# A change to a kernel

A Trainium2 kernel in raw Bass for eight cores. Each change is traced through the code before it is run; then its result is given, and at the end why.

## The inputs

From the reference program:

~~~python
D_MODEL = 2048
BATCH = 32
SEQ = 256
DEPTH = 1
DEC_BATCH = 2
DEC_SEQ = 1024
PAST_LEN = 256
GRID_W = 64
D_SSM = 1024
SSM_CH = 16
SSM_GROUPS = D_SSM // SSM_CH
SSM_STATE = 64
N_HEADS = 8
N_KV_HEADS = 2
HEAD_DIM = 128
Q_PER_KV = N_HEADS // N_KV_HEADS
D_ATTN = N_HEADS * HEAD_DIM
D_KV = N_KV_HEADS * HEAD_DIM
WINDOW = 128
BLOCK = 128
D_FF = 5632
CONV_WIDTH = 3
ROPE_THETA = 10000.0
EPS = 1e-6
NEG_INF = -1e30
IN_COLS = D_SSM + D_ATTN + 2 * D_KV + 2 * D_MODEL
def setup_inputs(seed: int = 0) -> dict:
    key = jax.random.key(seed)
    ks = jax.random.split(key, 32)
    nrm = jax.random.normal
    f32 = jnp.float32
    L = DEPTH
    lam_im_base = math.pi * jnp.arange(SSM_STATE, dtype=f32)
    return {
        'x_prompt': nrm(ks[0], (BATCH, SEQ, D_MODEL), f32),
        'x_sample': nrm(ks[1], (DEC_BATCH, DEC_SEQ, D_MODEL), f32),
        'cache_k': nrm(ks[2], (DEC_BATCH, L, PAST_LEN, N_KV_HEADS, HEAD_DIM), f32),
        'cache_v': nrm(ks[3], (DEC_BATCH, L, PAST_LEN, N_KV_HEADS, HEAD_DIM), f32),
        'state_ssm_re': 0.1 * nrm(ks[4], (DEC_BATCH, L, 2, SSM_GROUPS, SSM_STATE), f32),
        'state_ssm_im': 0.1 * nrm(ks[5], (DEC_BATCH, L, 2, SSM_GROUPS, SSM_STATE), f32),
        'c': nrm(ks[6], (DEC_BATCH, D_MODEL), f32),
        'c_ctx': nrm(ks[7], (D_MODEL,), f32),
        'norm_mix_g': 1.0 + 0.01 * nrm(ks[8], (L, D_MODEL), f32),
        'norm_ffn_g': 1.0 + 0.01 * nrm(ks[9], (L, D_MODEL), f32),
        'w_mod': 0.5 * D_MODEL ** -0.5 * nrm(ks[10], (L, D_MODEL, 6 * D_MODEL), f32),
        'b_mod': 0.01 * nrm(ks[11], (L, 6 * D_MODEL), f32),
        'w_in': D_MODEL ** -0.5 * nrm(ks[12], (L, D_MODEL, IN_COLS), f32),
        'ssm_lambda_re': -0.5 + 0.01 * nrm(ks[13], (L, 2, SSM_GROUPS, SSM_STATE), f32),
        'ssm_lambda_im': lam_im_base + 0.01 * nrm(ks[14], (L, 2, SSM_GROUPS, SSM_STATE), f32),
        'ssm_log_dt': jax.random.uniform(ks[15], (L, 2, SSM_GROUPS), f32,
                                         minval=math.log(1e-3), maxval=math.log(1e-1)),
        'ssm_b_re': (2 * SSM_CH) ** -0.5 * nrm(ks[16], (L, 2, SSM_GROUPS, SSM_STATE, SSM_CH), f32),
        'ssm_b_im': (2 * SSM_CH) ** -0.5 * nrm(ks[17], (L, 2, SSM_GROUPS, SSM_STATE, SSM_CH), f32),
        'ssm_c_re': SSM_STATE ** -0.5 * nrm(ks[18], (L, 2, SSM_GROUPS, SSM_CH, SSM_STATE), f32),
        'ssm_c_im': SSM_STATE ** -0.5 * nrm(ks[19], (L, 2, SSM_GROUPS, SSM_CH, SSM_STATE), f32),
        'ssm_d': nrm(ks[20], (L, D_SSM), f32),
        'w_glu': D_SSM ** -0.5 * nrm(ks[21], (L, D_SSM, D_SSM), f32),
        'attn_sink': 0.5 * nrm(ks[22], (L, N_HEADS), f32),
        'w_ssm_o': D_SSM ** -0.5 * nrm(ks[23], (L, D_SSM, D_MODEL), f32),
        'w_attn_o': D_ATTN ** -0.5 * nrm(ks[24], (L, D_ATTN, D_MODEL), f32),
        'w_out': D_MODEL ** -0.5 * nrm(ks[25], (L, D_MODEL, D_MODEL), f32),
        'w_up': D_MODEL ** -0.5 * nrm(ks[26], (L, D_MODEL, 2 * D_FF), f32),
        'conv_w': CONV_WIDTH ** -0.5 * nrm(ks[27], (L, CONV_WIDTH, 2 * D_FF), f32),
        'conv_b': 0.01 * nrm(ks[28], (L, 2 * D_FF), f32),
        'w_down': D_FF ** -0.5 * nrm(ks[29], (L, D_FF, D_MODEL), f32),
        'final_norm_g': 1.0 + 0.01 * nrm(ks[30], (D_MODEL,), f32),
    }
~~~

## The kernel

This version passes the check below. Parts that the changes do not touch are left out, as marked.

~~~python
import math
import numpy as np
import concourse.bass as bass
import concourse.mybir as mybir
from concourse.bass_utils import run_bass_kernel_spmd
F32 = mybir.dt.float32
BF16 = mybir.dt.bfloat16
ACT = mybir.ActivationFunctionType
ALU = mybir.AluOpType
AX = mybir.AxisListType
NTOK = 1280
NJ = 160
TB = [(0, 480), (480, 480), (960, 320)]
TBF = [(0, 512), (512, 512), (1024, 256)]
D = 2048
DFF = 5632
GC = 8
NG = 64 // GC
SCALE = 128 ** -0.5
EPS = 1e-6
PI = math.pi
IN_SPECS = {
# ... lines 23 to 34 left out
OUT_SPECS = {"yT": (128, 16, NTOK), "kTo": (256, NTOK), "vTo": (256, NTOK), "hfin": (128, 2, 64, 5)}
# ... lines 36 to 42 left out
class Book:
# ... lines 44 to 54 left out
    def done(self, name, *keys, by=1):
        n = self.now[name] = self.now.get(name, 0) + by
        for k in keys:
            self.value[name, k] = n
        return self.sem(name), by
    def at(self, name, key):
        return self.sem(name), self.value.get((name, key), 1 if self.first else None)
class Banks:
    def __init__(self, book, psum, ids):
        self.book = book
        self.psum = psum
        self.ids = ids
        self.n = 0
        self.held = {}
    def take(self, e, name, key):
        i = self.ids[self.n % len(self.ids)]
        self.n += 1
        if i in self.held:
            e.wait_ge(*self.book.at(*self.held[i]))
# ... lines 74 to 79 stand in the diff
def emit(nc, value, place):
    book = Book(nc, value, place)
    done, at = book.done, book.at
    din = {k: nc.dram_tensor(k, list(s), F32, kind="ExternalInput").ap() for k, s in IN_SPECS.items()}
    dout = {k: nc.dram_tensor(k, list(s), F32, kind="ExternalOutput").ap() for k, s in OUT_SPECS.items()}
    def scr(name, shape, dt=F32):
        return nc.dram_tensor(name, list(shape), dt).ap()
# ... lines 87 to 90 left out
    x1_T = scr("x1_T", [2048, NTOK])
    x2_T = scr("x2_T", [2048, NTOK])
    slab_T = scr("slab_T", [2, NG, 128, NSLAB])
    base0 = (nc.sbuf_base + 31) // 32 * 32
    cur = [base0]
    def tile(name, n, dt=F32):
        t = nc.alloc_sbuf_tensor_at(name, [128, n], dt, offset=cur[0]).ap()
        cur[0] += (n * (4 if dt == F32 else 2) + 31) // 32 * 32
        assert cur[0] <= 229344, (name, cur[0])
        return t
    psum = nc.alloc_psum_tensor("psum", [128, 4096], F32).ap()
    psum_b = psum.bitcast(BF16)
    ring = Banks(book, psum, [4, 5, 6, 7])
    wring = Banks(book, psum, [0, 1, 2, 3])
    def bank(i):
        return psum[:, i * 512:(i + 1) * 512]
    def flat(name):
        src = din[name]
        if len(src.shape) == 3:
            return src.rearrange("p a b -> p (a b)")
        if len(src.shape) == 4:
            return src.rearrange("p a b c -> p (a b c)")
        return src
# ... lines 114 to 120 left out
    sgn = const("sgn", "sgn_f")
    ident_b = tile("ident_b", 128, BF16)
    ones_b = tile("ones_b", 128, BF16)
    psw_b = tile("psw_b", 128, BF16)
    scb = tile("scb", 32, BF16)
    modv = tile("modv", 192)
# ... lines 127 to 132 stand in the diff
    BASE = cur[0]
    scv = scb.rearrange("p (k c) -> p k c", c=2)
    modv3 = modv.rearrange("p (c t) -> p c t", t=2)
    a1v = a1.rearrange("p (k t) -> p k t", t=2)
    a2v = a2.rearrange("p (k t) -> p k t", t=2)
    gv = gvec.rearrange("p (a k) -> p a k", a=3)
    sh1 = modv3[:, 0:16, :]
    g1 = modv3[:, 32:48, :]
    sh2 = modv3[:, 48:64, :]
    g2 = modv3[:, 80:96, :]
# ... lines 143 to 146 left out
    def part_a(t):
        return ij(t)[:, :, 0:128]
    def part_b(t):
        return ij(t)[:, :, 128:NJ]
    worder = [("wmod", b) for b in range(16)] + [("wu", b) for b in range(4)]
    fills = []
    nmod = 16
    for i, (nm, b) in enumerate([("wqk", b) for b in range(6)] + [("wgs", b) for b in range(8)] + [("wga", b) for b in range(8)]):
        worder.append((nm, b))
        fills += [(nm, m, ti) for m in (2 * b, 2 * b + 1) for ti in range(3)]
        for _ in range(1 + i % 2 if i < 20 else 1):
            if nmod < 48:
                worder.append(("wmod", nmod))
                fills.append(("wmod", nmod, 0))
                nmod += 1
    assert nmod == 48
    n_mix = len(worder)
    worder += [("wglu", b) for b in range(2)]
    for b in range(4):
        worder += [("wso", b), ("wao", b)]
# ... lines 167 to 174 stand in the diff
    def wsem(nm, b):
        return "w%d" % (windex[nm, b] % NS)
    def pool_weights(e, lo, hi):
        for i in range(lo, hi):
            nm, b = worder[i]
            n = int(np.prod(IN_SPECS[nm][2:]))
            if i >= NS:
# ... lines 182 to 187 stand in the diff
        for who in ("pe", "act", "dve", "sp"):
            e.wait_ge(*at("stage_" + who, p))
    cur[0] = XM
    ssmb_t = tile("ssmb_f", 2048)
    pre = {nm: tile("pre_" + nm, 64) for nm in ("dt", "th", "mg", "c", "s", "inv", "nre", "nim", "fre", "fim", "ta", "tb", "tc")}
    for nm, n in (("pc", 9), ("ps", 9), ("rp", 9), ("rn", 8), ("Rc", 10), ("Rs", 10), ("t1", 16), ("t2", 16)):
        pre[nm] = tile("pre_" + nm, n * 64)
    assert cur[0] <= BASE
    cur[0] = BASE
# ... lines 197 to 199 left out
    for nm, n in (("Pc", 17), ("Ps", 17)):
# ... lines 201 to 215 left out
    cur[0] = BASE
# ... lines 217 to 244 left out
    zt_at = cur[0]
    zt = tile("zt", GC * NJ)
    cur[0] = zt_at
# ... lines 248 to 253 left out
    cur[0] = BASE + 2 * NTOK * 2
# ... lines 255 to 264 left out
    cv3 = const("cv", "cv_b", BF16).rearrange("p (t c) -> p t c", t=2)
    Pq = [tile("Pq%d" % i, NTOK) for i in range(2)]
    Qq = [tile("Qq%d" % i, NTOK) for i in range(2)]
    NP = 3
    pex = [tile("pex%d" % i, 656, BF16) for i in range(NP)]
    pT = [tile("pT%d" % i, 640, BF16) for i in range(NP)]
# ... lines 271 to 283 stand in the diff
    acc = {"a": tile("accA", NTOK), "b": tile("accB", NTOK)}
    edl = {"a": tile("edlA", NJ), "b": tile("edlB", NJ)}
    edr = {"a": tile("edrA", NJ), "b": tile("edrB", NJ)}
# ... lines 287 to 302 stand in the diff
            e.dma_start(out=t, in_=flat(nm)).then_inc(*done("const0", "all", by=16))
        for bi in range(4):
            e.dma_start(out=x3[:, :, bi * 320:(bi + 1) * 320], in_=din["xT"][:, :, bi * 320:(bi + 1) * 320]).then_inc(
                *done("ld_x0%d" % bi, "x", by=16))
            if bi == 1:
                e.dma_start(out=ssmb_t, in_=din["ssmb"][0].rearrange("p a n -> p (a n)")).then_inc(*done("ld_b", 0, by=16))
        for d in range(2):
            e.wait_ge(*at("pre_dve", (d, "end")))
            e.dma_start(out=slab_T[d].rearrange("q p n -> p q n"), in_=PS3).then_inc(*done("st_slab", d, by=16))
            if d == 0:
                e.dma_start(out=ssmb_t, in_=din["ssmb"][1].rearrange("p a n -> p (a n)")).then_inc(*done("ld_b", 1, by=16))
        e.wait_ge(*at("st_slab", 1))
    def pool_consts(e):
        e.dma_start(out=ident_b, in_=din["ident"]).then_inc(*done("const_b", "all", by=16))
        e.dma_start(out=psw_b, in_=din["psw"]).then_inc(*done("const_b", "all", by=16))
    psm = bank(0)
    def pe_mod_a(e, b):
        if b == 0:
            e.wait_ge(*at("scb", "all"))
        e.wait_ge(*at(wsem("wmod", b), ("wmod", b)))
        wv = weights("wmod", b, 16)
        for mi in range(2):
            ci = b * 2 + mi
            for k in range(16):
                mm = e.matmul(psm[:, ci * 2:ci * 2 + 2], lhsT=wv[:, k, mi * 128:(mi + 1) * 128], rhs=scv[:, k, :],
                              start=(k == 0), stop=(k == 15))
        mm.then_inc(*done("pe_lin", ("w", "wmod", b)))
    def pe_norm1(e, bi):
        if bi == 0:
            e.wait_ge(*at("ones", "all"))
        sq3 = sq_t.rearrange("p (k t) -> p k t", k=16)
        ps = ring.take(e, "n1_act", ("rt", bi))
        e.wait_ge(*at("n1_act", ("sq", bi)))
# ... lines 336 to 343 left out
    def act_norm1(e, bi):
# ... lines 345 to 347 left out
        e.activation(out=sq_t.rearrange("p (k t) -> p k t", k=16), in_=x3[:, :, bi * 320:(bi + 1) * 320], func=ACT.Square).then_inc(
            *done("n1_act", ("sq", bi)))
        e.wait_ge(*at("n1_pe", bi))
        if bi >= 1:
            e.wait_ge(*at("n1_dve", ("rstd", bi - 1)))
        e.activation(out=rt_t, in_=ring.of("n1_act", ("rt", bi))[:, :320], func=ACT.Sqrt, scale=1.0 / D, bias=EPS).then_inc(
            *done("n1_act", ("rt", bi)))
    def dve_norm1(e, bi):
        xb = x3[:, :, bi * 320:(bi + 1) * 320]
        e.wait_ge(*at("n1_act", ("rt", bi)))
        if bi >= 1:
            e.wait_ge(*at("n1_dve", ("xn", bi - 1)))
        e.reciprocal(out=rs_t, in_=rt_t).then_inc(*done("n1_dve", ("rstd", bi)))
# ... lines 361 to 380 left out
    def act_apply1(e):
        e.wait_ge(*at("gain", ("A", 1)))
        for k in range(1, 16, 2):
            for ci, part in ((0, part_a), (1, part_b)):
                e.activation(out=part(xm3[:, k, :]), in_=part(x3[:, k, :]), func=ACT.Identity, scale=a1v[:, k, ci:ci + 1],
                             bias=sh1[:, k, ci:ci + 1]).then_inc(*done("xm_act", k))
    def act_pre(e, d):
        S = pre
# ... lines 389 to 403 left out
        S = pre
# ... lines 405 to 478 left out
        for nm, by, sc, of_ in (("L7imS", rp, sg_p, ps_), ("LCreS", rn, sg_p, pc), ("LCim", rn, -1.0, ps_)):
# ... lines 480 to 504 left out
        e.reciprocal(out=S["inv"], in_=S["ta"]).then_inc(*s)
# ... lines 506 to 546 left out
    def pe_fills(e, n):
        for nm, m, ti in next_fills("pe", n):
            if nm == "wmod":
                ps = ring.take(e, "ev_act", (nm, m, ti))
                e.wait_ge(*at(wsem(nm, m), (nm, m)))
                wv = weights(nm, m, 16)
# ... lines 553 to 562 left out
            wv = weights(nm, b, 16)
            ps = ring.take(e, "ev_act", (nm, m, ti))
# ... lines 565 to 570 left out
    def act_fills(e, n):
        for nm, m, ti in next_fills("act", n):
            ps = ring.of("ev_act", (nm, m, ti))
            e.wait_ge(*at("pe_lin", (nm, m, ti)))
            if nm == "wmod":
                for mi in range(2):
                    ci = 2 * m + mi
# ... lines 578 to 584 left out
            if is_v(nm, m):
                to = vT3[:, m - 10, :].rearrange("p (j i) -> p i j", i=8)[:, t0 // NJ:(t0 + n_) // NJ, :]
# ... lines 587 to 589 left out
    def sp_fills(e, n):
        for nm, m, ti in next_fills("sp", n):
# ... lines 592 to 597 left out
            if nm == "wqk":
                if m < 10:
                    e.dma_start(out=qk_T[m * 128:(m + 1) * 128, t0:t0 + n_], in_=stage[i % NSG][:, :n_]).then_inc(*done(st, i, by=16))
                if m >= 8:
                    to = dout["kTo" if m < 10 else "vTo"]
# ... lines 603 to 607 left out
    def pe_u(e, m):
# ... lines 609 to 611 left out
        wv = weights("wu", b, 16)
        for ti, (t0, n_) in enumerate(TB):
            ps = ring.take(e, "ev_act", ("wu", m, ti))
# ... lines 615 to 623 left out
        for ti, (t0, n_) in enumerate(TB):
# ... lines 625 to 632 left out
    def sp_u_back(e, m):
        src = u_T[m * 128:(m + 1) * 128, :].rearrange("(g c) (s j) -> s c g j", g=GC, s=8)
# ... lines 635 to 646 left out
        for nm, t in CONST1:
# ... lines 648 to 720 left out
    def pe_swap(e, w, src, r):
        for q in range(2):
            ps = ring.take(e, "ss_act", ("sw" + w, r, q))
# ... lines 724 to 734 left out
    def pe_turn(e, w, src, r):
        for q in range(2):
            ps = ring.take(e, "ss_act", ("W" + w, r, q))
# ... lines 738 to 749 left out
    def pe_m(e, r):
        for q in range(2):
            ps = ring.take(e, "ss_dve", ("mask", r, q))
# ... lines 753 to 757 left out
    def pe_wu(e, r, t):
# ... lines 759 to 762 left out
        for w, src in (("st", Wst), ("sw", Wsw)):
            ps = wring.take(e, "ss_dve", ("WU" + w, r, t))
# ... lines 765 to 806 left out
    def pe_sel(e, r):
        gc, d = rounds[r]
        ps = ring.take(e, "ss_dve", ("sel", r))
# ... lines 810 to 822 left out
    def pe_y(e, gc, t):
        lo, hi = TRIO[t]
        r = 2 * gc
        ps = ring.take(e, "ss_act", ("y", gc, t))
# ... lines 827 to 850 left out
    def sp_z(e, gc):
        to = z_T[gc * 128:(gc + 1) * 128, :].rearrange("(g c) (i j) -> i c g j", g=GC, i=8)
# ... lines 853 to 990 left out
        for nm, t in (("ropeC", ropeC), ("ropeS", ropeS), ("sink", sink)):
# ... lines 992 to 1022 left out
    def dve_rope_sum(e, h):
# ... lines 1024 to 1026 left out
        if h < 8:
            to = qT3[:, h, :].rearrange("p (j i) -> p i j", i=8)
# ... lines 1029 to 1123 left out
        e.reciprocal(out=stat[t % 6][:, 2:3], in_=stat[t % 6][:, 1:2]).then_inc(*done("at_dve", ("rec", t)))
# ... lines 1125 to 1129 left out
    def dve_oT(e, t):
        h, qt = tiles[t]
        e.wait_ge(*at("at_pe", ("oT", t)))
        to = ij(osrc[:, h, :])[:, :, qt * 16:(qt + 1) * 16].rearrange("p i j -> p j i")
# ... lines 1134 to 1193 left out
    mtiles = [("mrg", m, ti) for m in range(16) for ti in range(3)]
    otiles = [("wout", m, ti) for m in range(16) for ti in range(3)]
    NG_ = len(gtiles)
    def pe_linear(e, nm, nblk, Kc, NB, src_k, evac):
        for b in range(nblk):
            e.wait_ge(*at(wsem(nm, b), (nm, b)))
            wv = weights(nm, b, Kc)
            for mi in range(NB // 128):
                m = b * (NB // 128) + mi
                for ti, (t0, n) in enumerate(TB):
                    ps = ring.take(e, evac, (nm, m, ti))
                    for k in range(Kc):
                        mm = e.matmul(ps[:, :n], lhsT=wv[:, k, mi * 128:(mi + 1) * 128], rhs=src_k(k)[:, t0:t0 + n],
                                      start=(k == 0), stop=(k == Kc - 1))
                    if mi == NB // 128 - 1 and ti == 2:
                        mm.then_inc(*done("pe_lin", (nm, m, ti), ("w", nm, b)))
                    else:
                        mm.then_inc(*done("pe_lin", (nm, m, ti)))
    def pe_merge(e):
        e.wait_ge(*at("ld_z", "all"))
        pe_linear(e, "wglu", 2, 8, 512, lambda k: zsrc[:, k, :], "ev_act")
        e.wait_ge(*at("glu", ("wglu", 7, 2)))
        for b in range(4):
            e.wait_ge(*at(wsem("wso", b), ("wso", b)))
            e.wait_ge(*at(wsem("wao", b), ("wao", b)))
            wS, wA = weights("wso", b, 8), weights("wao", b, 8)
            for mi in range(4):
                m = b * 4 + mi
                for ti, (t0, n) in enumerate(TB):
                    psA = ring.take(e, "ev_dve", ("mrgA", m, ti))
                    psB = ring.take(e, "ev_dve", ("mrgB", m, ti))
# ... lines 1225 to 1227 left out
                    mm.then_inc(*done("pe_lin", ("mrgA", m, ti)))
                    for k in range(8):
                        mm = e.matmul(psB[:, :n], lhsT=wA[:, k, mi * 128:(mi + 1) * 128], rhs=osrc[:, k, t0:t0 + n],
                                      start=(k == 0), stop=(k == 7))
                    if mi == 3 and ti == 2:
                        mm.then_inc(*done("pe_lin", ("mrgB", m, ti), ("w", "wso", b), ("w", "wao", b)))
                    else:
                        mm.then_inc(*done("pe_lin", ("mrgB", m, ti)))
        e.wait_ge(*at("mrg", ("mrg", 15, 2)))
# ... lines 1237 to 1243 stand in the diff
                e.wait_ge(*at("glu", gtiles[i - NST]))
            e.dma_start(out=aux[i % NST][:, :n], in_=z_T[m * 128:(m + 1) * 128, t0:t0 + n]).then_inc(*done(aux_slot(i), i, by=16))
        for j, (nm, m, ti) in enumerate(mtiles):
            t0, n = TB[ti]
            i = NG_ + 2 * j
            for w in range(2):
                if j < 3:
                    e.wait_ge(*at("glu", gtiles[i + w - NST]))
                else:
# ... lines 1253 to 1280 stand in the diff
            e.wait_ge(*at("pe_lin", key))
# ... lines 1282 to 1290 stand in the diff
            nm, m, ti = key
            t0, n = TB[ti]
            e.wait_ge(*at("ev_act", key))
            e.wait_ge(*at(aux_slot(i), i))
            e.tensor_tensor(out=z2src[:, m, t0:t0 + n], in0=stg[i % NST][:, :n], in1=aux[i % NST][:, :n], op=ALU.mult).then_inc(
                *done("glu", key))
        for j in range(len(mtiles) + 1):
            if j < len(mtiles):
                nm, m, ti = mtiles[j]
                t0, n = TB[ti]
                i = NG_ + 2 * j
                if j < 3:
                    e.wait_ge(*at("glu", gtiles[-1]))
                else:
                    e.wait_ge(*at("mrg", mtiles[j - 3]))
                for w, part in enumerate(("mrgA", "mrgB")):
                    e.wait_ge(*at("pe_lin", (part, m, ti)))
                    e.wait_ge(*at(aux_slot(i + w), i + w))
                    e.tensor_tensor(out=stg[(i + w) % NST][:, :n], in0=ring.of("ev_dve", (part, m, ti))[:, :n], in1=aux[(i + w) % NST][:, :n],
                                    op=ALU.mult).then_inc(*done("ev_dve", (part, m, ti)))
            if j >= 1:
                nm, m, ti = mtiles[j - 1]
                t0, n = TB[ti]
                i = NG_ + 2 * (j - 1)
# ... lines 1315 to 1407 stand in the diff
                                          rhs=xm2v[:, k, t0:t0 + n], start=(k == 0), stop=(k == 15))
                    if mi == 1:
                        mm.then_inc(*done("pe_lin", ("up", m, w), ("w", "wup" + w, b)))
                    else:
                        mm.then_inc(*done("pe_lin", ("up", m, w)))
    def act_up(e):
        e.wait_ge(*at("const7", "all"))
        for m in range(44):
            for w, base in (("a", 0), ("b", 2048)):
                cm = m if w == "a" else m + 44
                e.wait_ge(*at("pe_lin", ("up", m, w)))
                if m > 0:
                    e.wait_ge(*at("up_dve", ("act", m - 1)))
                e.activation(out=acc[w], in_=psum[:, base:base + NTOK], func=ACT.Identity, scale=convw[:, 1, cm:cm + 1],
                             bias=convb[:, cm:cm + 1]).then_inc(*done("up_act", ("c", m, w)))
            e.wait_ge(*at("up_dve", ("er", m, "a")))
            e.activation(out=acc["a"], in_=acc["a"], func=ACT.Silu).then_inc(*done("up_act", ("silu", m)))
    def dve_up(e):
        e.wait_ge(*at("const7", "all"))
        for m in range(44):
            for w, base in (("a", 0), ("b", 2048)):
                cm = m if w == "a" else m + 44
                hp = psum[:, base:base + NTOK]
                A = acc[w]
                e.wait_ge(*at("up_act", ("c", m, w)))
                if m > 0:
                    e.wait_ge(*at("up_dve", ("er", m - 1, w)))
                e.scalar_tensor_tensor(out=edl[w][:, 1:NJ], in0=hp[:, 1120:1279], scalar=convw[:, 0, cm:cm + 1], in1=edge[:, 0, 1:NJ],
                                       op0=ALU.mult, op1=ALU.mult).then_inc(*done("up_dve", ("l", m, w)))
                e.scalar_tensor_tensor(out=edr[w][:, 0:NJ - 1], in0=hp[:, 1:NJ], scalar=convw[:, 2, cm:cm + 1], in1=edge[:, 1, 0:NJ - 1],
                                       op0=ALU.mult, op1=ALU.mult).then_inc(*done("up_dve", ("lr", m, w)))
                e.scalar_tensor_tensor(out=A[:, NJ:NTOK], in0=hp[:, 0:NTOK - NJ], scalar=convw[:, 0, cm:cm + 1], in1=A[:, NJ:NTOK],
                                       op0=ALU.mult, op1=ALU.add).then_inc(*done("up_dve", ("ml", m, w)))
                e.wait_ge(*at("up_dve", ("ml", m, w)))
                e.scalar_tensor_tensor(out=A[:, 0:NTOK - NJ], in0=hp[:, NJ:NTOK], scalar=convw[:, 2, cm:cm + 1], in1=A[:, 0:NTOK - NJ],
                                       op0=ALU.mult, op1=ALU.add).then_inc(*done("up_dve", ("r", m, w)))
                e.wait_ge(*at("up_dve", ("r", m, w)))
                e.tensor_tensor(out=A[:, 1:NJ], in0=A[:, 1:NJ], in1=edl[w][:, 1:NJ], op=ALU.add).then_inc(*done("up_dve", ("el", m, w)))
                e.tensor_tensor(out=A[:, 1120:1279], in0=A[:, 1120:1279], in1=edr[w][:, 0:NJ - 1], op=ALU.add).then_inc(
                    *done("up_dve", ("er", m, w)))
# ... lines 1448 to 1512 stand in the diff
    def sp(e):
        sp_start(e)
        step(e, "sp", 0)
        sp_mix(e)
        step(e, "sp", 1)
# ... lines 1518 to 1531 stand in the diff
        pe_mix(e)
        step(e, "pe", 1)
        pe_att(e)
# ... lines 1535 to 1548 stand in the diff
        act_pre(e, 0)
        act_norm1(e, 0)
        act_norm1(e, 1)
        act_pre(e, 1)
        act_norm1(e, 2)
        act_norm1(e, 3)
        act_apply1(e)
        step(e, "act", 0)
        act_mix(e)
        step(e, "act", 1)
# ... lines 1559 to 1571 stand in the diff
        dve_norm1(e, 0)
        dve_norm1(e, 1)
        dve_pre(e, 1)
        dve_norm1(e, 2)
        dve_norm1(e, 3)
        dve_modv_a(e)
        dve_apply1(e)
        step(e, "dve", 0)
        dve_mix(e)
        step(e, "dve", 1)
# ... lines 1582 to 1601 stand in the diff
        block.scalar(act)
        block.vector(dve)
        block.gpsimd(pool)
def build():
    value, place = {}, {}
    emit(bass.Bass("TRN2", target_bir_lowering=False), value, place)
# ... lines 1608 to 1617 left out
def kernel(x_prompt, x_sample, cache_k, cache_v, state_ssm_re, state_ssm_im, c, c_ctx,
# ... lines 1619 to 1664 left out
        bi = bim[d].transpose(1, 0, 2).reshape(64, 1024)
# ... lines 1666 to 1700 left out
    for core in range(8):
# ... lines 1702 to 1717 left out
        edge = np.ones((128, 2, NJ), np.float32)
# ... lines 1719 to 1748 left out
        m.update(bm=bm, mask=mask, edge=edge, ropeC=np.ascontiguousarray(rC[:, tok]), ropeS=np.ascontiguousarray(rS[:, tok]), ckT=ck, cv=cv)
# ... lines 1750 to 1764 left out
    for core in range(8):
# ... lines 1766 to 1779 left out
        for (sidx_, t0) in seqs:
# ... lines 1781 to 1789 left out
~~~

## The check

Each version is built for the chip and then run in the instruction-level simulator with its race detector on. The run must end, and the outputs must be finite and agree with the reference within bounds. A version can fail by a data race, a semaphore race, a deadlock, NaN or inf, wrong values, a read of memory that it has not written, or a refusal by the build. The simulator fills memory that was never written with NaN and refuses most reads of bytes that still belong to an earlier tile. The race detector takes semaphore waits and drains, with what follows from them, as order. Queue order serves between TensorE's matmuls and transposes, except in the row-tile case below; on another engine it does not order a compute instruction's write after an earlier compute instruction's read, whatever the distance. It also counts as data races, when nothing orders them, two engines on one PSUM bank and 32-partition quadrant, reads included; two matmuls from different row tiles of one tiling mode into one bank and quadrant; and two Pool instructions in which different Q7 cores both read or both write the same 16 partitions, the cores being counted from each operand's start partition. A wait on an engine's compute instruction covers its earlier compute instructions. Most reads of SBUF or PSUM bytes last written under another tensor's name are refused, padding included.

## Change 1, to the kernel above

~~~diff
--- before.py
+++ after.py
@@ -74,6 +74,10 @@
         self.held[i] = (name, key)
         self.book.place[name, key] = i
         return self.psum[:, i * 512:(i + 1) * 512]
+    def cleared(self, e, banks):
+        for i in banks:
+            if i in self.held:
+                e.wait_ge(*self.book.at(*self.held[i]))
     def of(self, name, key):
         i = self.book.place.get((name, key), 0)
         return self.psum[:, i * 512:(i + 1) * 512]
@@ -127,6 +131,7 @@
     a1 = tile("a1", 32)
     a2 = tile("a2", 32)
     NS = 4
+    WB = cur[0]
     wbuf = [tile("wbuf%d" % i, 4096, BF16) for i in range(NS)]
     XM = cur[0]
     xm3 = tile("xm", 16 * NTOK, BF16).rearrange("p (k t) -> p k t", k=16)
@@ -167,8 +172,8 @@
     worder += [("wout", b) for b in range(8)]
     for b in range(22):
         worder += [("wupa", b), ("wupb", b)]
-    worder += [("wdown", b) for b in range(32)]
     windex = {w: i for i, w in enumerate(worder)}
+    assert [windex[w] % NS for w in (("wupa", 20), ("wupb", 20), ("wupa", 21), ("wupb", 21))] == [0, 1, 2, 3]
     def weights(nm, b, k):
         n = int(np.prod(IN_SPECS[nm][2:]))
         return wbuf[windex[nm, b] % NS][:, :n].rearrange("p (k n) -> p k n", k=k)
@@ -182,6 +187,17 @@
                 e.wait_ge(*at("pe_lin", ("w",) + worder[i - NS]))
             e.dma_start(out=wbuf[i % NS][:, :n], in_=din[nm][b].rearrange("p k n -> p (k n)")).then_inc(
                 *done("w%d" % (i % NS), (nm, b), by=16))
+    def pool_wdown(e):
+        for b in range(32):
+            if b == 0:
+                e.wait_ge(*at("pe_lin", ("w", "wupa", 20)))
+            if b == 1:
+                e.wait_ge(*at("pe_lin", ("w", "wupb", 20)))
+            if b == 2:
+                e.wait_ge(*at("pe_lin", ("w", "wupa", 21)))
+            if b >= NDS:
+                e.wait_ge(*at("pe_lin", ("w", "wdown", b - NDS)))
+            e.dma_start(out=wd[b % NDS], in_=din["wdown"][b].rearrange("p k n -> p (k n)")).then_inc(*done("wd%d" % (b % NDS), b, by=16))
     def arrive(e, who, p):
         e.drain().then_inc(*done("stage_" + who, p))
     def meet(e, p):
@@ -271,13 +287,27 @@
     stat = [tile("stat%d" % i, 8) for i in range(6)]
     ob = [tile("ob%d" % i, 128, BF16) for i in range(NP)]
     v3 = v_tm.rearrange("p (t c) -> p t c", c=256)
+    END = 229344
     cur[0] = XM
     msrc = tile("msrc", 16 * NTOK, BF16).rearrange("p (k t) -> p k t", k=16)
     cur[0] = BASE + 2 * NTOK * 2 + 2 * 8 * NTOK * 2
     z2src = tile("z2src", 8 * NTOK, BF16).rearrange("p (k t) -> p k t", k=8)
     NST = 6
+    free_at = cur[0]
+    cur[0] = END - 2 * NST * 480 * 4 - 4 * NTOK * 4 - 2 * NTOK * 2
+    sqs = [tile("sqs%d" % i, NTOK) for i in range(2)]
+    rt = tile("rt", NTOK)
+    rs = tile("rs", NTOK)
+    ssq_b = tile("ssq_b", NTOK, BF16)
     stg = [tile("stg%d" % i, 480) for i in range(NST)]
     aux = [tile("aux%d" % i, 480) for i in range(NST)]
+    x1 = []
+    x1_free = []
+    for m in range(16):
+        cur[0] = END - 2 * NST * 480 * 4 - 4 * NTOK * 4 - 2 * NTOK * 2 - (m + 1) * NTOK * 4
+        x1_free.append(cur[0] >= free_at)
+        x1.append(tile("x1_%d" % m, NTOK))
+    assert cur[0] >= BASE
     cur[0] = XM
     xm2v = tile("xm2", 16 * NTOK, BF16).rearrange("p (k t) -> p k t", k=16)
     act3 = tile("act", 44 * NTOK, BF16).rearrange("p (k t) -> p k t", k=44)
@@ -287,16 +317,23 @@
     convw = const("convw", "convw_f").rearrange("p (w c) -> p w c", w=3)
     convb = const("convb", "convb_f")
     edge = const("edge", "edge_f").rearrange("p (w j) -> p w j", w=2)
-    cur[0] = XM
-    dst_ = [tile("dstg%d" % i, 480) for i in range(NST)]
-    daux = [tile("daux%d" % i, 480) for i in range(NST)]
-    def rms_tiles(tag):
-        return [(tile("%s_x%d" % (tag, i), 16 * 320), tile("%s_sq%d" % (tag, i), 16 * 320, BF16),
-                 tile("%s_rt%d" % (tag, i), 320), tile("%s_rs%d" % (tag, i), 320)) for i in range(2)]
-    cur[0] = BASE
-    n2 = rms_tiles("n2")
-    cur[0] = BASE
-    nf = rms_tiles("nf")
+    ffn_end = cur[0]
+    NDS = 3
+    cur[0] = WB
+    wd = [tile("wd%d" % i, 22 * 128, BF16) for i in range(NDS)]
+    row_at = [XM + i * NTOK * 4 for i in range(8)] + [BASE + 44 * NTOK * 2 + i * NTOK * 4 for i in range(4)]
+    row_at += [WB + NDS * 22 * 256 + i * NTOK * 4 for i in range(3)] + [BASE]
+    assert row_at[11] + NTOK * 4 <= END and row_at[14] + NTOK * 4 <= XM
+    x2 = []
+    for m in range(16):
+        cur[0] = row_at[m]
+        x2.append(tile("x2_%d" % m, NTOK))
+    cur[0] = row_at[11] + NTOK * 4
+    fsq = tile("fsq", 480, BF16)
+    cur[0] = BASE + NTOK * 4
+    frt = tile("frt", NTOK)
+    frs = tile("frs", NTOK)
+    fsq_b = tile("fsq_b", NTOK, BF16)
     CONST0 = (("cond", cond_f), ("bmod", bmod), ("gvec", gvec), ("sgn", sgn), ("ssmp", ssmp_t), ("psw", psw_f), ("mmask", mmask))
     def sp_start(e):
         for nm, t in CONST0:
@@ -1237,7 +1274,12 @@
         pe_linear(e, "wout", 8, 16, 256, lambda k: msrc[:, k, :], "ev_dve")
     def aux_slot(i):
         return "ld_x%d" % (i % NST)
+    def sp_x1_load(e, m):
+        e.dma_start(out=x1[m], in_=din["xT"][:, m, :]).then_inc(*done("ld_x1_%d" % m, "x", by=16))
     def sp_merge(e):
+        for m in range(16):
+            if x1_free[m]:
+                sp_x1_load(e, m)
         for i, (nm, m, ti) in enumerate(gtiles):
             t0, n = TB[ti]
             if i >= NST:
@@ -1253,28 +1295,16 @@
                     e.wait_ge(*at("ev_dve", (("mrgA", "mrgB")[w],) + mtiles[j - 3][1:]))
                 e.dma_start(out=aux[(i + w) % NST][:, :n], in_=sg_T[2048 * w + m * 128:2048 * w + (m + 1) * 128, t0:t0 + n]).then_inc(
                     *done(aux_slot(i + w), i + w, by=16))
-        base = NG_ + 2 * len(mtiles)
-        def store(j):
-            nm, m, ti = otiles[j]
-            t0, n = TB[ti]
-            i = base + j
-            e.wait_ge(*at("ev_dve", otiles[j]))
-            e.dma_start(out=x1_T[m * 128:(m + 1) * 128, t0:t0 + n], in_=stg[i % NST][:, :n]).then_inc(*done("st_x%d" % (i % NST), j, by=16))
-        for j, (nm, m, ti) in enumerate(otiles):
-            t0, n = TB[ti]
-            i = base + j
-            if j < NST:
-                jj = len(mtiles) - 3 + j // 2
-                e.wait_ge(*at("ev_dve", (("mrgA", "mrgB")[j % 2],) + mtiles[jj][1:]))
-            else:
-                e.wait_ge(*at("ev_dve", otiles[j - NST]))
-            e.dma_start(out=aux[i % NST][:, :n], in_=din["xT"][:, m, t0:t0 + n]).then_inc(*done(aux_slot(i), i, by=16))
-            if j >= 5:
-                store(j - 5)
-        for j in range(len(otiles) - 5, len(otiles)):
-            store(j)
-        for j in range(len(otiles) - NST, len(otiles)):
-            e.wait_ge(*at("st_x%d" % ((base + j) % NST), j))
+        e.wait_ge(*at("pe_lin", ("mrgB", 15, 2)))
+        for m in range(16):
+            if not x1_free[m]:
+                sp_x1_load(e, m)
+        e.wait_ge(*at("mrg", mtiles[-1]))
+        for nm, t in (("convw", convw), ("convb", convb), ("edge", edge)):
+            e.dma_start(out=t, in_=din[nm]).then_inc(*done("const7", "all", by=16))
+        for m in range(16):
+            e.wait_ge(*at("ev_dve", ("wout", m, 2)))
+            e.dma_start(out=x1_T[m * 128:(m + 1) * 128, :], in_=x1[m]).then_inc(*done("st_x1", "all", by=16))
     def act_merge(e):
         for i, key in enumerate(gtiles):
             n = TB[key[2]][1]
@@ -1282,9 +1312,18 @@
             if i >= NST:
                 e.wait_ge(*at("glu", gtiles[i - NST]))
             e.activation(out=stg[i % NST][:, :n], in_=ring.of("ev_act", key)[:, :n], func=ACT.Sigmoid).then_inc(*done("ev_act", key))
+        for m in range(16):
+            for t0, n, ti in ([(0, NTOK, 2)] if m < 15 else [(t0, n, ti) for ti, (t0, n) in enumerate(TB)]):
+                e.wait_ge(*at("ev_dve", ("wout", m, ti)))
+                if m == 0:
+                    e.wait_ge(*at("mrg", mtiles[-1]))
+                if m >= 2:
+                    e.wait_ge(*at("n2_dve", ("ssq", m - 1)))
+                e.activation(out=sqs[1 if m == 0 else 0][:, t0:t0 + n], in_=x1[m][:, t0:t0 + n], func=ACT.Square).then_inc(
+                    *done("n2_act", ("sq", m, ti)))
     def gated(e, to, ps, gate, x, m, t0, n, key):
         for ci, part in ((0, part_a), (1, part_b)):
-            e.scalar_tensor_tensor(out=part(to[:, :n]), in0=part(ps[:, :n]), scalar=gate[:, m, ci:ci + 1], in1=part(x[:, :n]),
+            e.scalar_tensor_tensor(out=part(to), in0=part(ps[:, :n]), scalar=gate[:, m, ci:ci + 1], in1=part(x),
                                    op0=ALU.mult, op1=ALU.add).then_inc(*done("ev_dve", key))
     def dve_merge(e):
         for i, key in enumerate(gtiles):
@@ -1315,93 +1354,77 @@
                 e.wait_ge(*at("ev_dve", ("mrgB", m, ti)))
                 e.tensor_tensor(out=msrc[:, m, t0:t0 + n], in0=stg[i % NST][:, :n], in1=stg[(i + 1) % NST][:, :n], op=ALU.add).then_inc(
                     *done("mrg", mtiles[j - 1]))
-        base = NG_ + 2 * len(mtiles)
-        for j, key in enumerate(otiles):
-            nm, m, ti = key
-            t0, n = TB[ti]
-            i = base + j
-            if j >= NST:
-                e.wait_ge(*at("st_x%d" % (i % NST), j - NST))
-            else:
-                e.wait_ge(*at("mrg", mtiles[len(mtiles) - 3 + j // 2]))
-            e.wait_ge(*at("pe_lin", key))
-            e.wait_ge(*at(aux_slot(i), i))
-            gated(e, stg[i % NST], ring.of("ev_dve", key), g1, aux[i % NST], m, t0, n, key)
-    def sp_norm_loads(e, tag, sets, src, used):
-        for bi in range(4):
-            if bi >= 2:
-                for name, key in used(bi - 2):
-                    e.wait_ge(*at(name, key))
-            e.dma_start(out=sets[bi % 2][0].rearrange("p (k t) -> p k t", k=16), in_=src[:, :, bi * 320:(bi + 1) * 320]).then_inc(
-                *done("%s_ld%d" % (tag, bi % 2), bi, by=16))
-    def pe_norm(e, tag, sets):
-        for bi in range(4):
-            sq3 = sets[bi % 2][1].rearrange("p (k t) -> p k t", k=16)
-            ps = ring.take(e, tag + "_act", ("rt", bi))
-            e.wait_ge(*at(tag + "_act", ("sq", bi)))
-            for k in range(16):
-                mm = e.matmul(ps[:, :320], lhsT=ones_b, rhs=sq3[:, k, :], start=(k == 0), stop=(k == 15))
-            mm.then_inc(*done(tag + "_pe", bi))
-    def act_norm(e, tag, sets, out):
-        for bi in range(4):
-            x, sq, rt, rs = sets[bi % 2]
-            x_ = x.rearrange("p (k t) -> p k t", k=16)
-            e.wait_ge(*at("%s_ld%d" % (tag, bi % 2), bi))
-            if bi >= 2:
-                e.wait_ge(*at(tag + "_pe", bi - 2))
-            e.activation(out=sq, in_=x, func=ACT.Square).then_inc(*done(tag + "_act", ("sq", bi)))
-            e.wait_ge(*at(tag + "_pe", bi))
-            if bi >= 2:
-                e.wait_ge(*at(tag + "_dve", ("rstd", bi - 2)))
-            e.activation(out=rt, in_=ring.of(tag + "_act", ("rt", bi))[:, :320], func=ACT.Sqrt, scale=1.0 / D, bias=EPS).then_inc(
-                *done(tag + "_act", ("rt", bi)))
-            e.wait_ge(*at(tag + "_dve", ("xn", bi)))
-            for k in range(1, 16, 2):
-                out(e, x_[:, k, :], k, bi)
-    def dve_norm(e, tag, sets, out):
-        for bi in range(4):
-            x, sq, rt, rs = sets[bi % 2]
-            x_ = x.rearrange("p (k t) -> p k t", k=16)
-            e.wait_ge(*at(tag + "_act", ("rt", bi)))
-            e.reciprocal(out=rs, in_=rt).then_inc(*done(tag + "_dve", ("rstd", bi)))
-            e.wait_ge(*at(tag + "_dve", ("rstd", bi)))
-            e.tensor_tensor(out=x_, in0=x_, in1=rs.unsqueeze(1).broadcast_to([128, 16, 320]), op=ALU.mult).then_inc(
-                *done(tag + "_dve", ("xn", bi)))
-            e.wait_ge(*at(tag + "_dve", ("xn", bi)))
-            for k in range(0, 16, 2):
-                out(e, x_[:, k, :], k, bi)
-    def norm_used(tag):
-        return lambda bi: ((tag + "_act", ("out", bi)), (tag + "_dve", ("out", bi)))
-    def act_out2(e, x, k, bi):
-        to = xm2v[:, k, bi * 320:(bi + 1) * 320]
-        for ci, part in ((0, part_a), (1, part_b)):
-            e.activation(out=part(to), in_=part(x), func=ACT.Identity, scale=a2v[:, k, ci:ci + 1], bias=sh2[:, k, ci:ci + 1]).then_inc(
-                *done("n2_act", ("out", bi)))
-    def dve_out2(e, x, k, bi):
-        to = xm2v[:, k, bi * 320:(bi + 1) * 320]
-        for ci, part in ((0, part_a), (1, part_b)):
-            e.tensor_scalar(out=part(to), in0=part(x), scalar1=a2v[:, k, ci:ci + 1], scalar2=sh2[:, k, ci:ci + 1], op0=ALU.mult,
-                            op1=ALU.add).then_inc(*done("n2_dve", ("out", bi)))
-    def act_outf(e, x, k, bi):
-        e.activation(out=x, in_=x, func=ACT.Identity, scale=gv[:, 2, k:k + 1]).then_inc(*done("nf_act", ("out", bi)))
-    def dve_outf(e, x, k, bi):
-        e.tensor_scalar(out=x, in0=x, scalar1=gv[:, 2, k:k + 1], scalar2=None, op0=ALU.mult).then_inc(*done("nf_dve", ("out", bi)))
-    def sp_up(e):
-        for nm, t in (("convw", convw), ("convb", convb), ("edge", edge)):
-            e.dma_start(out=t, in_=din[nm]).then_inc(*done("const7", "all", by=16))
-        e.wait_ge(*at("const7", "all"))
+        for m in range(16):
+            e.wait_ge(*at("ld_x1_%d" % m, "x"))
+            for ti, (t0, n) in enumerate(TB):
+                key = ("wout", m, ti)
+                e.wait_ge(*at("pe_lin", key))
+                gated(e, x1[m][:, t0:t0 + n], ring.of("ev_dve", key), g1, x1[m][:, t0:t0 + n], m, t0, n, key)
+                if ti == 0 and m >= 2:
+                    dve_ssq(e, m - 1)
+        for ti, (t0, n) in enumerate(TB):
+            e.wait_ge(*at("n2_act", ("sq", 15, ti)))
+            e.tensor_tensor(out=ssq_b[:, t0:t0 + n], in0=sqs[1][:, t0:t0 + n], in1=sqs[0][:, t0:t0 + n], op=ALU.add).then_inc(
+                *done("n2_dve", ("ssq", 15, ti)))
+    def dve_ssq(e, m):
+        e.wait_ge(*at("n2_act", ("sq", m, 2)))
+        if m >= 2:
+            e.wait_ge(*at("n2_dve", ("ssq", m - 1)))
+        e.tensor_tensor(out=sqs[1], in0=sqs[1], in1=sqs[0], op=ALU.add).then_inc(*done("n2_dve", ("ssq", m)))
+    def pe_norm2(e):
+        for ti, (t0, n) in enumerate(TB):
+            ps = ring.take(e, "n2_act", ("rt", ti))
+            e.wait_ge(*at("n2_dve", ("ssq", 15, ti)))
+            e.matmul(ps[:, :n], lhsT=ones_b, rhs=ssq_b[:, t0:t0 + n], start=True, stop=True).then_inc(*done("n2_pe", ti))
+    def act_norm2(e):
+        for ti, (t0, n) in enumerate(TB):
+            e.wait_ge(*at("n2_pe", ti))
+            e.activation(out=rt[:, t0:t0 + n], in_=ring.of("n2_act", ("rt", ti))[:, :n], func=ACT.Sqrt, scale=1.0 / D, bias=EPS).then_inc(
+                *done("n2_act", ("rt", ti)))
+        for k in range(16):
+            if k % 4 < 3:
+                e.wait_ge(*at("n2_dve", ("xn", k)))
+                for ci, part in ((0, part_a), (1, part_b)):
+                    e.activation(out=part(xm2v[:, k, :]), in_=part(x1[k]), func=ACT.Identity, scale=a2v[:, k, ci:ci + 1],
+                                 bias=sh2[:, k, ci:ci + 1]).then_inc(*done("n2_act", ("out", k)))
+    def dve_norm2(e):
+        for ti, (t0, n) in enumerate(TB):
+            e.wait_ge(*at("n2_act", ("rt", ti)))
+            e.reciprocal(out=rs[:, t0:t0 + n], in_=rt[:, t0:t0 + n]).then_inc(*done("n2_dve", ("rstd", ti)))
+        e.wait_ge(*at("n2_dve", ("rstd", 2)))
+        e.wait_ge(*at("st_x1", "all"))
+        for k in range(16):
+            e.tensor_tensor(out=x1[k], in0=x1[k], in1=rs, op=ALU.mult).then_inc(*done("n2_dve", ("xn", k)))
+            if k % 4 == 3:
+                e.wait_ge(*at("n2_dve", ("xn", k)))
+                for ci, part in ((0, part_a), (1, part_b)):
+                    e.tensor_scalar(out=part(xm2v[:, k, :]), in0=part(x1[k]), scalar1=a2v[:, k, ci:ci + 1], scalar2=sh2[:, k, ci:ci + 1],
+                                    op0=ALU.mult, op1=ALU.add).then_inc(*done("n2_dve", ("out", k)))
     def pe_up(e):
+        ring.cleared(e, (0, 1, 2, 4, 5, 6))
+        e.wait_ge(*at(wsem("wupa", 0), ("wupa", 0)))
+        e.wait_ge(*at(wsem("wupb", 0), ("wupb", 0)))
+        wv = {"a": weights("wupa", 0, 16), "b": weights("wupb", 0, 16)}
+        for k in range(16):
+            e.wait_ge(*at("n2_dve" if k % 4 == 3 else "n2_act", ("out", k)))
+            for w, base in (("a", 0), ("b", 2048)):
+                for ti, (t0, n) in enumerate(TBF):
+                    mm = e.matmul(psum[:, base + t0:base + t0 + n], lhsT=wv[w][:, k, 0:128], rhs=xm2v[:, k, t0:t0 + n],
+                                  start=(k == 0), stop=(k == 15))
+                if k == 15:
+                    mm.then_inc(*done("pe_lin", ("up", 0, w)))
         for b in range(22):
             e.wait_ge(*at(wsem("wupa", b), ("wupa", b)))
             wv = {"a": weights("wupa", b, 16), "b": weights("wupb", b, 16)}
             for mi in range(2):
                 m = b * 2 + mi
+                if m == 0:
+                    continue
                 for w, base in (("a", 0), ("b", 2048)):
                     if w == "b" and mi == 0:
                         e.wait_ge(*at(wsem("wupb", b), ("wupb", b)))
-                    if m > 0:
-                        e.wait_ge(*at("up_act", ("c", m - 1, w)))
-                        e.wait_ge(*at("up_dve", ("r", m - 1, w)))
+                    e.wait_ge(*at("up_act", ("c", m - 1, w)))
+                    e.wait_ge(*at("up_dve", ("r", m - 1, w)))
                     for ti, (t0, n) in enumerate(TBF):
                         for k in range(16):
                             mm = e.matmul(psum[:, base + t0:base + t0 + n], lhsT=wv[w][:, k, mi * 128:(mi + 1) * 128],
@@ -1448,65 +1471,86 @@
             e.wait_ge(*at("up_dve", ("er", m, "b")))
             e.wait_ge(*at("up_act", ("silu", m)))
             e.tensor_tensor(out=act3[:, m, :], in0=acc["a"], in1=acc["b"], op=ALU.mult).then_inc(*done("up_dve", ("act", m)))
-    dtiles = [("wdown", m, ti) for m in range(16) for ti in range(3)]
+    dring = Banks(book, psum, [3, 0, 1, 2, 4])
+    for i in (0, 1, 2):
+        dring.held[i] = ("up_dve", ("r", 43, "a"))
+    dring.held[4] = ("up_dve", ("r", 43, "b"))
+    def sums(ti):
+        return bank(5 + ti)[:, :TB[ti][1]]
     def sp_down(e):
-        def store(j):
-            nm, m, ti = dtiles[j]
-            t0, n = TB[ti]
-            e.wait_ge(*at("ev_dve", dtiles[j]))
-            e.dma_start(out=x2_T[m * 128:(m + 1) * 128, t0:t0 + n], in_=dst_[j % NST][:, :n]).then_inc(*done("st_y%d" % (j % NST), j, by=16))
-        for j, (nm, m, ti) in enumerate(dtiles):
-            t0, n = TB[ti]
-            if j >= NST:
-                e.wait_ge(*at("ev_dve", dtiles[j - NST]))
-            e.dma_start(out=daux[j % NST][:, :n], in_=x1_T[m * 128:(m + 1) * 128, t0:t0 + n]).then_inc(*done("ld_y%d" % (j % NST), j, by=16))
-            if j >= 5:
-                store(j - 5)
-        for j in range(len(dtiles) - 5, len(dtiles)):
-            store(j)
-        for j in range(len(dtiles) - NST, len(dtiles)):
-            e.wait_ge(*at("st_y%d" % (j % NST), j))
+        for m in range(16):
+            if m == 0:
+                e.wait_ge(*at("pe_lin", ("up", 43, "b")))
+            if m == 8:
+                e.wait_ge(*at("up_dve", ("act", 43)))
+            if m == 15:
+                e.wait_ge(*at("pe_lin", ("w", "wdown", 30)))
+            e.dma_start(out=x2[m], in_=x1_T[m * 128:(m + 1) * 128, :]).then_inc(*done("ld_x2_%d" % m, "x", by=16))
+        for m in range(16):
+            e.wait_ge(*at("nf_dve", ("out", m)))
+            e.dma_start(out=dout["yT"][:, m, :], in_=x2[m]).then_inc(*done("out_y", "all", by=16))
+        e.wait_ge(*at("out_y", "all"))
     def pe_down(e):
         for m in range(16):
-            banks = [ring.take(e, "ev_dve", ("wdown", m, ti)) for ti in range(3)]
+            banks = [dring.take(e, "ev_dve", ("wdown", m, ti)) for ti in range(3)]
             for half in range(2):
                 b = 2 * m + half
-                e.wait_ge(*at(wsem("wdown", b), ("wdown", b)))
-                wv = weights("wdown", b, 22)
+                e.wait_ge(*at("wd%d" % (b % NDS), b))
+                if m == 0:
+                    e.wait_ge(*at("up_dve", ("act", 21 if half == 0 else 43)))
+                wv = wd[b % NDS].rearrange("p (k n) -> p k n", k=22)
                 for ti, (t0, n) in enumerate(TB):
                     for k in range(22):
                         mm = e.matmul(banks[ti][:, :n], lhsT=wv[:, k, :], rhs=act3[:, half * 22 + k, t0:t0 + n],
                                       start=(half == 0 and k == 0), stop=(half == 1 and k == 21))
+                    if half == 0 and ti == 2:
+                        mm.then_inc(*done("pe_lin", ("w", "wdown", b)))
                     if half == 1 and ti < 2:
                         mm.then_inc(*done("pe_lin", ("wdown", m, ti)))
-                    elif ti == 2:
+                    elif half == 1:
                         mm.then_inc(*done("pe_lin", ("wdown", m, ti), ("w", "wdown", b)))
+    def act_down(e):
+        for m in range(16):
+            for ti, (t0, n) in enumerate(TB):
+                e.wait_ge(*at("ev_dve", ("wdown", m, ti)))
+                if m > 0 or ti > 0:
+                    e.wait_ge(*at("nf_dve", ("ssq", m, ti - 1) if ti > 0 else ("ssq", m - 1, 2)))
+                e.activation(out=fsq[:, :n], in_=x2[m][:, t0:t0 + n], func=ACT.Square).then_inc(*done("nf_act", ("sq", m, ti)))
+    def dve_fsq(e, m, ti):
+        t0, n = TB[ti]
+        e.wait_ge(*at("nf_act", ("sq", m, ti)))
+        if m == 0:
+            e.tensor_copy(out=sums(ti), in_=fsq[:, :n]).then_inc(*done("nf_dve", ("ssq", m, ti)))
+            return
+        e.wait_ge(*at("nf_dve", ("ssq", m - 1, ti)))
+        e.tensor_tensor(out=sums(ti) if m < 15 else fsq_b[:, t0:t0 + n], in0=sums(ti), in1=fsq[:, :n], op=ALU.add).then_inc(
+            *done("nf_dve", ("ssq", m, ti)))
     def dve_down(e):
-        for j, key in enumerate(dtiles):
-            nm, m, ti = key
-            t0, n = TB[ti]
-            e.wait_ge(*at("pe_lin", key))
-            e.wait_ge(*at("ld_y%d" % (j % NST), j))
-            if j >= NST:
-                e.wait_ge(*at("st_y%d" % (j % NST), j - NST))
-            gated(e, dst_[j % NST], ring.of("ev_dve", key), g2, daux[j % NST], m, t0, n, key)
-    def sp_final(e):
-        x2v = x2_T.rearrange("(k p) t -> p k t", p=128)
-        def store(bi):
-            for name, key in norm_used("nf")(bi):
-                e.wait_ge(*at(name, key))
-            e.dma_start(out=dout["yT"][:, :, bi * 320:(bi + 1) * 320], in_=nf[bi % 2][0].rearrange("p (k t) -> p k t", k=16)).then_inc(
-                *done("out_y%d" % (bi % 2), bi, by=16))
-        for bi in range(4):
-            if bi >= 2:
-                store(bi - 2)
-                e.wait_ge(*at("out_y%d" % (bi % 2), bi - 2))
-            e.dma_start(out=nf[bi % 2][0].rearrange("p (k t) -> p k t", k=16), in_=x2v[:, :, bi * 320:(bi + 1) * 320]).then_inc(
-                *done("nf_ld%d" % (bi % 2), bi, by=16))
-        store(2)
-        store(3)
-        e.wait_ge(*at("out_y0", 2))
-        e.wait_ge(*at("out_y1", 3))
+        for m in range(16):
+            e.wait_ge(*at("ld_x2_%d" % m, "x"))
+            for ti, (t0, n) in enumerate(TB):
+                key = ("wdown", m, ti)
+                e.wait_ge(*at("pe_lin", key))
+                gated(e, x2[m][:, t0:t0 + n], dring.of("ev_dve", key), g2, x2[m][:, t0:t0 + n], m, t0, n, key)
+                dve_fsq(e, m, ti)
+    def pe_final(e):
+        for ti, (t0, n) in enumerate(TB):
+            ps = dring.take(e, "nf_act", ("rt", ti))
+            e.wait_ge(*at("nf_dve", ("ssq", 15, ti)))
+            e.matmul(ps[:, :n], lhsT=ones_b, rhs=fsq_b[:, t0:t0 + n], start=True, stop=True).then_inc(*done("nf_pe", ti))
+    def act_final(e):
+        for ti, (t0, n) in enumerate(TB):
+            e.wait_ge(*at("nf_pe", ti))
+            e.activation(out=frt[:, t0:t0 + n], in_=dring.of("nf_act", ("rt", ti))[:, :n], func=ACT.Sqrt, scale=1.0 / D, bias=EPS).then_inc(
+                *done("nf_act", ("rt", ti)))
+    def dve_final(e):
+        for ti, (t0, n) in enumerate(TB):
+            e.wait_ge(*at("nf_act", ("rt", ti)))
+            e.reciprocal(out=frs[:, t0:t0 + n], in_=frt[:, t0:t0 + n]).then_inc(*done("nf_dve", ("rstd", ti)))
+        e.wait_ge(*at("nf_dve", ("rstd", 2)))
+        for m in range(16):
+            e.scalar_tensor_tensor(out=x2[m], in0=x2[m], scalar=gv[:, 2, m:m + 1], in1=frs, op0=ALU.mult, op1=ALU.mult).then_inc(
+                *done("nf_dve", ("out", m)))
     def step(e, who, p):
         arrive(e, who, p)
         meet(e, p)
@@ -1518,14 +1562,7 @@
         sp_att(e)
         step(e, "sp", 2)
         sp_merge(e)
-        step(e, "sp", 3)
-        sp_norm_loads(e, "n2", n2, x1_T.rearrange("(k p) t -> p k t", p=128), norm_used("n2"))
-        step(e, "sp", 4)
-        sp_up(e)
-        step(e, "sp", 5)
         sp_down(e)
-        step(e, "sp", 6)
-        sp_final(e)
     def pe(e):
         pe_start(e)
         arrive(e, "pe", 0)
@@ -1535,14 +1572,10 @@
         step(e, "pe", 2)
         ring.ids = list(range(8))
         pe_merge(e)
-        step(e, "pe", 3)
-        pe_norm(e, "n2", n2)
-        step(e, "pe", 4)
+        pe_norm2(e)
         pe_up(e)
-        step(e, "pe", 5)
         pe_down(e)
-        step(e, "pe", 6)
-        pe_norm(e, "nf", nf)
+        pe_final(e)
     def act(e):
         e.wait_ge(*at("const0", "all"))
         e.activation(out=scb, in_=cond_f, func=ACT.Silu).then_inc(*done("scb", "all"))
@@ -1559,13 +1592,10 @@
         act_att(e)
         step(e, "act", 2)
         act_merge(e)
-        step(e, "act", 3)
-        act_norm(e, "n2", n2, act_out2)
-        step(e, "act", 4)
+        act_norm2(e)
         act_up(e)
-        step(e, "act", 5)
-        step(e, "act", 6)
-        act_norm(e, "nf", nf, act_outf)
+        act_down(e)
+        act_final(e)
     def dve(e):
         e.memset(ones_b, 1.0).then_inc(*done("ones", "all"))
         dve_pre(e, 0)
@@ -1582,20 +1612,17 @@
         dve_att(e)
         step(e, "dve", 2)
         dve_merge(e)
-        step(e, "dve", 3)
-        dve_norm(e, "n2", n2, dve_out2)
-        step(e, "dve", 4)
+        dve_norm2(e)
         dve_up(e)
-        step(e, "dve", 5)
         dve_down(e)
-        step(e, "dve", 6)
-        dve_norm(e, "nf", nf, dve_outf)
+        dve_final(e)
     def pool(e):
         pool_consts(e)
         pool_weights(e, 0, n_mix + NS)
         meet(e, 1)
         pool_att(e)
         pool_weights(e, n_mix + NS, len(worder))
+        pool_wdown(e)
     with nc.Block() as block:
         block.sync(sp)
         block.tensor(pe)
~~~

### Trace

1. The diff, hunk by hunk.
 - `Banks.cleared`: waits on the recorded holders of given banks. `WB` marks the start of `wbuf`.
 - `worder` loses `wdown`, a slot assertion is added, and `pool_wdown` fills `wd[0..2]` on `wd0..2`.
 - SBUF: `sqs`, `rt`, `rs`, `ssq_b`, `stg`, `aux`, sixteen `x1` rows; later `wd`, sixteen `x2` rows, `fsq`, `frt`, `frs`, `fsq_b`.
 - `sp_merge`: x1 loads, the `const7` loads, stores to `x1_T` on `st_x1`.
 - `act_merge`/`dve_merge`: squares and their running sum, x1 updated in place.
 - New `*_norm2`; `pe_up` runs m=0 with k outermost over banks 0-2 and 4-6.
 - Down: `dring` [3,0,1,2,4], sums in banks 5-7, in-place x2, new `*_final`.
 - Steps 3 to 6 disappear from all engines.

2. Weight order. Sixteen `wmod` + 4 `wu` + 22 fill weights + 32 `wmod` gives `n_mix`=74. Adding 2+8+8 gives 92, so `wupa` 20 is index 132, slot 0. The assertion holds.

3. `wd` bytes. Each buffer is 5632 B: wd0 WB+0..5632, wd1 5632..11264, wd2 11264..16896. `wbuf` slots are 8192 B, so wd0 is in slot 0, wd1 in slots 0-1, wd2 in 1-2. The waits are `("w","wupa",20)`, then `("w","wupb",20)`, then `("w","wupa",21)`, so the last reader of each slot is covered. Trip b=3 waits for `("w","wdown",0)`, incremented at half 0, `ti == 2`; b=31 waits for 28. PE has already waited for the earlier value on that `wd` semaphore, so two loads never share a count.

4. Merge layout in bytes. The start is 229344-23040-20480-5120=180704. `sqs` ends at 190944, `rt` 196064, `rs` 201184, `ssq_b` 203744, `stg` 215264, `aux` 226784. x1[0] is at 175584 and x1[15] at 98784. `free_at` is BASE+66560, above `z2src`. Rows below it load only after `("mrgB",15,2)`, the last PE read of that region; a wait on PE covers the earlier `wglu` and `mrgA` reads. `msrc` ends at BASE, and `assert cur[0] >= BASE`, tested after `tile` has advanced `cur[0]`, keeps x1[0] to x1[14] off it; x1[15] stays off it if BASE is at most 98784.

5. Do the early `const7` loads strike something live? `act3` takes 112640 B, `acc` 10240, `edl`/`edr` 2560, so `convw`..`edge` occupy BASE+125440..BASE+128128. They are issued after `at("mrg", mtiles[-1])`, when `stg` and `aux` have had their last reads. They are harmless if BASE is at least 78304; below that they would reach `ssq_b` or `rs`. BASE is WB+32768+40960, so the condition is WB ≥ 4576. The start value `nc.sbuf_base` and part of the constants are not printed. The Trainium skill, on SBUF, states a 16 KiB DMA scratch per partition; since the kernel's limit is 229344 of 229376, a scratch, if reserved, would sit at the bottom and put BASE above 90000. This stays open as a small risk. At the other end, `fsq` ends at BASE+134080, requiring BASE ≤ 95264; that total cannot be formed either.

6. The sum of squares. ACT m=0 writes `sqs[1]`, m=1 writes `sqs[0]`; m=2 waits for `("ssq",1)`. DVE issues `dve_ssq(1)` inside m=2 after ti=0, waiting for `("sq",1,2)`. Could this cycle? `("sq",1,2)` needs only x1 row 1, already finished. At m=15, ACT waits for `("ssq",14)`, which DVE issues after ti=0 of row 15. DVE's final adds wait for `("sq",15,ti)`; through ACT this implies `ssq` 14 as well, so the DVE read of `sqs[1]` is ordered despite having no direct wait.

7. x1 in place. `dve_norm2` multiplies x1 by `rs` after `("rstd",2)` and `at("st_x1", "all")`, total 256. Stores have read all rows, and the ACT squares are behind `("sq",15,2)`. Every xm2 row has one writer: k%4==3 DVE, otherwise ACT, each after `("xn", k)`. `msrc` shares these bytes; its PE reads precede the `wout` evacuations that DVE waited for.

8. `pe_up` m=0. Six groups are open in six separate banks, so no `first_mm` clears another group's bits. `cleared` waits for the holders of 0,1,2,4,5,6, including any `rt` tile. The k loop waits for the matching producer and marks `("up",0,w)` at k=15; `m == 0` is then skipped, and m=1 carries the weight release. For m=1 the `c` and `r` waits are present. ACT and DVE write `acc`, and DVE later writes `act3`, over dead x1/stg bytes: PE's k waits imply all norm2 reads finished.

9. Down banks. m=0 takes 3,0,1; m=1 takes 2,4,3. Seeds in `held` make 0,1,2 wait for `("r",43,"a")` and 4 for `("r",43,"b")`; the ACT reads precede those because DVE waited for `c`. Bank 3 has no seed: its ring contents were evacuated before norm2 finished, which PE waited for. Banks 5 and 6: DVE's first `tensor_copy` there waits for `("sq",0,0)`, which follows PE's half 1, which follows `("act",43)`, covering the old reads. Bank 7 held a ring tile evacuated long before. No other engine touches 5-7 afterwards. `tensor_tensor` has one PSUM input and an fp32 PSUM output, which is legal.

10. x2 rows. Rows 0-7 replace xm2 after `("up",43,"b")`. Rows 8-11 replace `acc` and constants after `("act",43)`. Rows 12-14 lie at WB+16896..32256, clear of wd2 and below XM. Row 15 at BASE covers `act3` rows 0-1 and waits for weight 30, the half-0 finish of m=15. Is that a cycle? PE reaches it using only banks freed by rows up to 14, which SP loaded earlier. `x1_T` is complete, since `st_x1` precedes norm2.

11. The final norm. `fsq` is one buffer: ACT waits for the preceding `ssq`, DVE for `sq`; each trip alternates. `ssq` m waits for `ssq` m-1 of that ti. `fsq_b` covers `act3` row 6, last read in half 0 of m=15, before `("wdown",15,ti)`. `frt` and `frs` come later over rows 2-5. `pe_final` takes banks 2,4,3 with evacuation waits. DVE scales x2 after `rstd` 2, and ACT's reads are behind `("sq",15,2)`. Output DMAs wait for `("out", m)`, then SP waits for `out_y`.

12. Values. Rounding the summed squares to bf16 is followed by a 128-way matmul into fp32, a small relative error. `gated` sees slices of the same shapes as before. New semaphores (32 row loads plus a few) are largely offset by the removed ones.

13. Weighing: no fault follows from a printed line. The riskiest access is the early `const7` load of step 5, closed for `stg`/`aux` by `e.wait_ge(*at("mrg", mtiles[-1]))` and otherwise resting on an unprinted base address. The removed barriers have point waits in their place. The forecast is a pass, with layout and an unseen bound as the residual risk.

Verdict before the run: it passes the check (chance of passing: 78 in 100).

### Result

The version passed the check. It also gave the right result on a Trainium2 chip.

## Why change 1 passed

A near version failed with a data race:

~~~text
RaceCondition: Single-core race (core 0)
WRITE(convw_f_210) without proper synchronization with prior op READ(aux2_182) which is DVE instruction #1456, but this WRITE is only synchronized with DVE instructions through #1451. The current op is SDMA packets on HWDGE queue of SP (qSPDynamicHW) engines 0,1,2,3,4,5,6,7,8,9,10,11,12,13,14,15 (#494 on engine 0).
Prior Instruction I-23202 : DVE TensorTensor out=[dt.float32@stg2_176_set:[[480, 128], [1, 480]]] in=[dt.float32@psum_set+2048:[[4096, 128], [1, 480]], dt.float32@aux2_182_set:[[480, 128], [1, 480]]] op=AluOpType.mult  update:S[ev_dve]++1
[cut]
~~~

From that version to this one:

~~~diff
--- before.py
+++ after.py
@@ -1300,4 +1300,5 @@
             if not x1_free[m]:
                 sp_x1_load(e, m)
+        e.wait_ge(*at("mrg", mtiles[-1]))
         for nm, t in (("convw", convw), ("convb", convb), ("edge", edge)):
             e.dma_start(out=t, in_=din[nm]).then_inc(*done("const7", "all", by=16))
~~~

`sp_merge` issues the `const7` loads early. Earlier their tiles were filled in `sp_up`, behind `step(e, "sp", 4)`; that barrier is gone, and `convw` lies over the merge's `aux`. The line that keeps it right is `e.wait_ge(*at("mrg", mtiles[-1]))`: the last merge add on DVE follows all the products that read `aux`, and a wait on an engine's compute instruction covers its earlier compute instructions (a rule of the check).

Without it, SP's last DVE wait is `("mrgB",)` of tile 44, made before tile 47's second load. Waiting for `("mrgB", 15, 2)` on PE proves only that the last matmul ended; PE's own bank wait there reaches back to tile 43, four tiles of two banks.

The message fits to the instruction. With tile 44's B product at #1451, there follow add 43, products 45A and 45B, add 44 and product 46A: #1456. With 24 glu tiles (the list is not printed; `("wglu", 7, 2)` is last), 46A has index 24+92=116, 116 mod 6 = 2, hence `aux2` and `stg2` as named. The DMA could replace gate values before DVE multiplied them.

The trace in hindsight. Step 5 decided it: it found the early loads over `stg`/`aux` and named the wait that the near version lacks. Step 5 rested on an unprinted base. The message settles much of that: `convw`, at BASE+125440 and 1056 B long, meets `aux2` at 219104 to 221024, so in that near version BASE lies between 92608 and 95584. That is above 78304, so `ssq_b` and `rs` are not reached. The build's success puts BASE at or below 95264, the `fsq` bound. Step 12 guessed at semaphores: 36 new names against 23 removed (`st_x1` was already a name, one of the old `st_x%d`); the build accepted them.

To carry over. When a barrier is removed and a DMA load moves earlier onto reused SBUF, check that the issuing engine waits for the last reader of the old bytes; the matmul that fed that reader does not prove the read is over.
